# A change to a kernel

A Trainium2 kernel in raw Bass. Each change is traced through the code before it is run; then its result is given, and at the end why.

## The inputs

From the reference program:

~~~python
D_MODEL = 1024
BATCH = 1
SEQ = 256
DEPTH = 2
HEAD_DIM = 64
MOBA_HEADS = 8
MOBA_BLOCK = 256
MOBA_TOPK = 3
SB_HEADS = 8
MLA_HEADS = 8
MLA_Q_LORA = 256
MLA_KV_LORA = 128
MLA_NOPE = 64
MLA_ROPE = 32
MLA_V = 64
MLA_QK = MLA_NOPE + MLA_ROPE
ROPE_THETA = 500000.0
PARTIAL_ROT = HEAD_DIM // 4
Q_BLOCK = 128
D_FF = 2816
N_BRANCH = 3
BRANCH_W = 512
N_SUB = 3
EPS = 1e-6
MOBA_W = MOBA_HEADS * HEAD_DIM
SB_W = SB_HEADS * HEAD_DIM
SPLIT_1 = 3 * MOBA_W
SPLIT_2 = SPLIT_1 + 3 * SB_W
SPLIT_3 = SPLIT_2 + MLA_Q_LORA
SPLIT_4 = SPLIT_3 + MLA_KV_LORA
SPLIT_5 = SPLIT_4 + MLA_ROPE
N_IN = SPLIT_5 + N_BRANCH * D_MODEL
ROPE_THETA_2 = 10000.0
NORM_EPS = 1e-6
BIG = 1e9
NSA_HEADS = 8
NSA_KV_GROUPS = 2
NSA_HEADS_PER_GROUP = NSA_HEADS // NSA_KV_GROUPS
CMP_BLOCK = 32
CMP_STRIDE = 16
CMP_HIDDEN = 256
SLC_BLOCK = 64
SLC_TOPK = 16
WINDOW = 512
NSA_WIDTH = NSA_HEADS * HEAD_DIM
NSA_KV_WIDTH = NSA_KV_GROUPS * HEAD_DIM
DIFF_HEADS = 4
DIFF_QK_WIDTH = DIFF_HEADS * 2 * HEAD_DIM
def setup_inputs(seed=0):
    out = dict(first_inputs(seed))
    for name, value in second_inputs(seed + 1).items():
        if name != "x":
            out[name + "_2"] = value
    return out
def setup_inputs(seed=0):
    import zlib
    import numpy as np
    out = dict(_drawn_inputs(seed))
    spreads = {}
    factors = {'mla_q_norm': 4.281,
     'cmp_pos_k_2': 25.289,
     'cmp_k_w2_2': 2.675,
     'cmp_pos_v_2': 5.178,
     'diff_lq1_2': 4.712,
     'diff_lk1_2': 8.0,
     'diff_lq2_2': 3.483,
     'diff_lk2_2': 8.0,
     'diff_subln_2': 4.208,
     'sgu_norm_2': 8.0,
     'b_merge_2': 8.0,
     'sgu_b_2': 3.443,
     'ffn_norm_2': 2.92}
    for name, (base, spread) in spreads.items():
        noise = np.random.default_rng([zlib.crc32(name.encode()), seed]).standard_normal(out[name].shape)
        drawn = base * np.exp(spread * noise) if base else spread * noise
        out[name] = __import__('jax').numpy.asarray(drawn.astype(out[name].dtype))
    for name, factor in factors.items():
        out[name] = (out[name] * factor).astype(out[name].dtype)
    return out
~~~

## The kernel

This version passes the check below. Parts that the changes do not touch are left out, as marked.

~~~python
import math
from collections import Counter
from contextlib import ExitStack, contextmanager
import numpy as np
import concourse.bass as bass
from concourse import mybir
F32 = mybir.dt.float32
F32R = mybir.dt.float32r
I32 = mybir.dt.int32
ALU = mybir.AluOpType
ACT = mybir.ActivationFunctionType
AX = mybir.AxisListType
P = 128
S = 256
D = 1024
KD = D // P
DEPTH = 2
# ... lines 18 to 68 left out
LAYER1 = {
# ... lines 70 to 76 left out
    "bank_done": 8, "t2_ready": 27, "t_ready": 16, "tile_used": 105, "w_ready": 8, "x_ready": 9, "y_ready":
# ... lines 78 to 85 left out
    "tr_ready": 12,
# ... lines 87 to 89 left out
LAYER2 = {
    "a_ready": 11, "aux_out": 5, "aux_ready": 5, "cl_ready": 1, "cp_ready": 1, "cs_ready": 1, "ct_out": 1,
    "ct_ready": 2, "cx_ready": 1, "e_ready": 24, "fills": 32, "g_chunks": 11, "gates": 12, "gh_pre": 1,
    "gh_ready": 1, "gl_ready": 1, "gu_free": 11, "gb_ready": 11, "ga_ready": 11, "ub_ready": 11, "ua_ready": 11, "h_ready": 16, "hi_ready": 75, "hx_ready": 2,
    "lam_exp": 1, "lam_pre": 1, "lo_ready": 75, "m_free": 6, "merges": 6, "mh_ready": 2, "mix_done": 1,
    "ml_ready": 2, "o_ready": 20, "odt_ready": 4, "oh_ready": 4, "ol_ready": 1, "p_ready": 20, "pairs": 8,
    "part_ready": 4, "pj_out": 32, "pt_ready": 20, "raw_full0": 25, "raw_full1": 25, "raw_full2": 25,
# ... lines 97 to 108 stand in the diff
ADA_BESIDE_2 = {"ada_used": 4, "ada_full0": 2, "ada_full1": 2}
class Tally:
# ... lines 111 to 118 left out
    def counts(self, name):
        self.n[name] += 1
        return self.sems[name], UNIT.get(name, 1)
    def next(self, name, k=1):
        self.n[name] += k
        return self.sems[name], self.value(name, self.n[name])
# ... lines 125 to 129 left out
        before = Counter(self.n)
# ... lines 131 to 136 left out
        before = Counter(self.n)
# ... lines 138 to 146 left out
def build(nc, w, ada, xin, cin, posin, const_in, block1_in, par1_in, block2_in, norms2_in, final_in, out):
    ctx = ExitStack()
    with ctx:
# ... lines 150 to 156 left out
        hhi, hlo = hx[:, 0, :, :], hx[:, 1, :, :]
# ... lines 158 to 170 left out
        rstd = sb("rstd", [2, S])
# ... lines 172 to 176 left out
        norms2_all = sb("norms2_all", [DEPTH * 16])
        r_sums = sb("r_sums", [2, 2])
        x_sums = sb("x_sums", [2, 2])
        part = sb("part", [4])
        r_res = sb("r_res", [2])
        r_x = sb("r_x", [2])
# ... lines 183 to 196 left out
        ps = ctx.enter_context(nc.psum_tensor("ps", [P, 8, 512], F32))
# ... lines 198 to 206 left out
        def p1(layer, name, i=0, n=None):
            a, b = (layer * N_PAR1 + at for at in PAR1[name])
# ... lines 209 to 211 left out
        unit_x = set_a[:, 8:16, :].rearrange("p (t c) s -> p t (c s)", t=2)
        g_row = set_b[:, 4:8, :].rearrange("p c s -> p (c s)")
# ... lines 214 to 219 stand in the diff
        ident = c("ident")
# ... lines 221 to 227 stand in the diff
                 "rot_mla0", "rot_mla1", "rot_mla2", "rot_mla3",
                 "s_ready", "sm_ready", "e_ready", "p_ready", "t_ready", "pt_ready", "o_ready",
                 "yhi_ready", "y_ready",
                 "z_ready", "zm_ready", "l_ready", "sp_ready", "r_ready", "arg_ready", "w_ready",
                 "kr_ready", "m_free", "mh_ready", "ml_ready",
                 "aux_ready", "aux_out", "xb_ready", "cl_ready", "cs_ready", "cx_ready", "cp_ready",
# ... lines 234 to 236 left out
                 "xb32_ready", "hx_ready", "vq_ready", "odt_ready", "wt_ready"]
# ... lines 238 to 277 left out
        gate_sum = set_b[:, 0:2, :]
        up_sum = set_b[:, 2:4, :]
# ... lines 280 to 336 left out
        def _(sp):
# ... lines 338 to 406 left out
            at = DEPTH * B1_TILES + (DEPTH - 1) * B2_TILES
# ... lines 408 to 412 left out
            for i in (0, 1, 3):
                t, at = i // 2, slice(i % 2 * 512, i % 2 * 512 + 512)
# ... lines 415 to 418 left out
        def _(pe):
# ... lines 420 to 422 left out
            fresh_h = [False]
# ... lines 424 to 432 left out
            def tile():
                slot = T.n["lo_ready"] % RING
                pe.wait_ge(*T.next("lo_ready"))
                return slot
# ... lines 437 to 455 left out
                last.then_inc(*T.counts("tile_used"))
# ... lines 457 to 490 left out
                chunk(bank, slot, 1).then_inc(*T.counts("tile_used"))
# ... lines 492 to 508 left out
                last.then_inc(*T.counts("tile_used"))
# ... lines 510 to 512 left out
                    value_rows(slot, value_banks[t], t, 1).then_inc(*T.counts("tile_used" if t else "part_ready"))
# ... lines 514 to 520 left out
                last.then_inc(*T.counts("tile_used"))
# ... lines 522 to 524 left out
            def turn_rows(between=0):
                for t in range(2):
                    for c_ in range(2):
                        pe.wait_ge(*T.next("u1_ready" if (t, c_) == (1, 0) else "u_ready"))
                        for m in range(4 * c_, 4 * c_ + 4):
                            at = (m % 2) * S + t * P
# ... lines 531 to 571 left out
            def open_pair():
                k = T.n["pairs"]
                T.n["pairs"] += 1
                if k >= 1:
                    pe.wait_ge(*T.nth("y_ready", k))
# ... lines 577 to 652 left out
            def merge_branch(n, bank=6, between=lambda: None):
# ... lines 654 to 674 left out
                last.then_inc(*T.counts("tile_used"))
                if bank == 6:
# ... lines 677 to 682 stand in the diff
                                  [(hhi[:, 4 * lower + k, t * P:(t + 1) * P], hlo[:, 4 * lower + k, t * P:(t + 1) * P],
                                    whi[:, slot, k * 512:(k + 1) * 512], wlo[:, slot, k * 512:(k + 1) * 512])
                                   for k in range(4)], start=(lower == 0), stop=(lower == 1))
                pe.wait_ge(*T.next("ml_ready"))
                for c_ in range(2):
                    slot = tile()
                    rows(slot, 0, c_, 0)
                    rows(slot, 0, c_, 1).then_inc(*T.counts("tile_used"))
                pe.wait_ge(*T.next("ml_ready"))
                pe.wait_ge(*T.nth("pj_out", T.n["fills"]))
                wait_bank6()
                if gate is not None:
                    gate_row(gate)
# ... lines 696 to 702 stand in the diff
            def wide(bank, slot, k, i, first):
                mm(ps[:, bank + i, :].rearrange("p (a s) -> p a s", a=2),
                   whi[:, slot, k * 256 + i * P:k * 256 + (i + 1) * P], hx[:, :, k, :], start=first, stop=False)
            def narrow(bank, slot, k, i, end):
                return mm(ps[:, bank + i, 0:S], wlo[:, slot, k * 256 + i * P:k * 256 + (i + 1) * P], hhi[:, k, :],
                          start=False, stop=end)
            def features_fresh(bank):
                slot = tile()
                for k in range(KD):
                    pe.wait_ge(*T.next("h_ready"))
                    for i in range(2):
                        wide(bank, slot, k, i, k == 0)
# ... lines 715 to 720 stand in the diff
                for i in range(2):
                    for k in range(KD):
                        wide(bank, slot, k, i, k == 0)
                pe.wait_ge(*T.next("lo_ready"))
                for i in range(2):
# ... lines 726 to 737 stand in the diff
                pe.wait_ge(*T.next("a_ready"))
                if gate is not None:
                    gate_row(gate)
                for c_, t in ((0, 0), (1, 0), (0, 1), (1, 1)):
# ... lines 742 to 744 left out
                                        wlo[:, slot, cc * D + c_ * 512:cc * D + (c_ + 1) * 512]) for cc in range(2)],
                                      start=first, stop=end, skip=True)
# ... lines 747 to 754 stand in the diff
                    for parity in (1, 0):
                        gate_up()
                        down(parity)
                gate_up()
                down(1)
                down(0, end=True, gate=gate)
                if not more:
                    return
                keep_busy(34 if gate is not None else 18, 7)
                turn_rows(between=5 if gate is not None else 0)
                keep_busy(8, 2)
# ... lines 766 to 770 left out
            for layer in range(DEPTH):
                with T.layer(LAYER1):
# ... lines 773 to 794 left out
                    features(open_fill(), slot, width=128, chunks=1).then_inc(*T.counts("tile_used"))
# ... lines 796 to 799 left out
                    def beside_sticks(s):
                        if s == 0:
                            slot = tile()
                            bank = open_fill()
                            blocks(ps[0:96, bank, 0:S], [(whi[:, slot, k * 96:(k + 1) * 96],
                                                          wlo[:, slot, k * 96:(k + 1) * 96],
                                                          hhi[:, k, :], hlo[:, k, :]) for k in range(KD)])\
                                .then_inc(*T.counts("tile_used"))
                            weigh(moba, 6, "pt_ready")
                            wait_bank6()
                            pe.wait_ge(*T.next("sq_ready", 2))
# ... lines 811 to 817 left out
                        elif s == 2:
                            slot = tile()
                            wait_h(3)
                            for i in range(4):
# ... lines 822 to 829 left out
                                last.then_inc(*T.counts("tile_used" if i == 3 else "part_ready"))
                        elif s == 4:
# ... lines 832 to 840 left out
                            for t in range(2):
# ... lines 842 to 847 left out
                                last.then_inc(*T.counts("tile_used" if t == 1 else "part_ready"))
# ... lines 849 to 880 left out
            for layer in range(DEPTH):
                with T.layer(LAYER2):
# ... lines 883 to 890 left out
                        tokens(open_fill(), slot).then_inc(*T.counts("tile_used"))
                    slot = tile()
                    features(open_fill(), slot, width=128, chunks=1).then_inc(*T.counts("tile_used"))
# ... lines 894 to 911 left out
                            last.then_inc(*T.counts("tile_used"))
# ... lines 913 to 1001 left out
                    for i in range(2):
                        pe.wait_ge(*T.next("sq_ready"))
# ... lines 1004 to 1021 left out
                    merge_gate()
                    pe.wait_ge(*T.next("gl_ready"))
                    merge_branch(2)
# ... lines 1025 to 1031 stand in the diff
            A = nc.scalar.activation
            def split_high():
                k = T.n["hi_ready"]
                slot = k % RING
                act.wait_ge(*T.next(f"raw_full{slot}"))
                if k - (RING - 1) >= 1:
                    act.wait_ge(*T.nth("tile_used", k - (RING - 1)))
                A(whi[:, slot, :], raw[:, slot, :], ACT.Copy).then_inc(*T.counts("hi_ready"))
            def split_ahead():
                if T.n["hi_ready"] < T.n["tile_used"] + RING:
                    split_high()
            def tile_done(wait=True):
                split_ahead()
                if wait:
                    act.wait_ge(*T.next("tile_used"))
                else:
                    T.n["tile_used"] += 1
# ... lines 1049 to 1051 left out
            def take(dst, scale=1.0, rows=P):
                A(dst, taken(rows).rearrange("p (a s) -> p a s", a=2) if len(dst.shape) == 3 else taken(rows),
                  ACT.Copy, scale=scale).then_inc(*T.counts("pj_out"))
# ... lines 1055 to 1058 left out
            def take_second(dst):
                act.wait_ge(*T.nth("tile_used", T.n["tile_used"]))
# ... lines 1061 to 1064 left out
            def squares(src, n, ready, dst=None):
                for j in range(n // 2):
                    if ready:
                        act.wait_ge(*T.next(ready))
                    A((sq if dst is None else dst)[:, 2 * j:2 * j + 2, :], src[:, 2 * j:2 * j + 2, :], ACT.Square)\
                        .then_inc(*T.counts("sq_ready"))
# ... lines 1071 to 1074 left out
            def root(n=1, bank=6):
# ... lines 1076 to 1078 left out
                A(rstd[:, 0:n, :], rstd[:, 0:n, :], ACT.Exp, scale=-0.5).then_inc(*T.counts("rstd_ready"))
# ... lines 1080 to 1086 left out
            def row_root(sums, t, col, dst, ready, after=None):
                act.drain()
                if after:
                    act.wait_ge(*T.next(after))
                A(part[:, col:col + 1], sums[:, t, 1:2], ACT.Ln, bias=part[:, col:col + 1], scale=1.0 / D)
                act.drain()
                A(dst[:, t:t + 1], part[:, col:col + 1], ACT.Exp, scale=-0.5).then_inc(*ready)
            def x_square(t, c_):
                act.wait_ge(*T.next("x_ready"))
                add_square(x[:, t, side(c_)], t, c_, x_sums)
                if c_ == 0:
                    first_half(x_sums, t, 2 + t)
            def result_square(t, c_):
                add_square(ps[:, 2 * t + c_, :], t, c_, r_sums).then_inc(*T.counts("bsq_ready"))
                if c_ == 0:
                    first_half(r_sums, t, t)
            def unit_rows(order, more=True):
# ... lines 1104 to 1111 left out
                A(unit_x[:, 1, side(0)], x[:, 1, side(0)], ACT.Copy, scale=r_x[:, 1:2]).then_inc(*T.counts("u1_ready"))
            def sublayer_end(plain, order, dones, midway=None, more=True):
                if plain:
                    for i, name in enumerate(dones):
                        T.n[name] += 1
                        if i == 1 and midway:
                            midway()
                    unit_rows(order[0:3], more)
                    return
                for i, (t, c_) in enumerate(order):
                    act.wait_ge(*T.next(dones[i]))
                    result_square(t, c_)
                    if c_ == 1:
                        row_root(r_sums, t, t, r_res, T.counts("gb_rms" if t else "ga_rms"))
                    if i == 1 and midway:
                        midway()
                unit_rows(((0, 0), (0, 1), (1, 0)))
            def sublayer_begin(gain, shift=None, new_gain=True):
                if new_gain:
                    act.wait_ge(*T.next("mods_ready"))
                for m in range(KD):
                    if m % 2 == 0:
                        act.wait_ge(*T.next("tr_ready"))
                    src = ps[:, H_BANK[m // 2], m % 2 * S:(m % 2 + 1) * S]
                    if shift is None:
                        A(hhi[:, m, :], src, ACT.Copy, scale=gain[:, m:m + 1]).then_inc(*T.counts("t2_ready"))
                        continue
                    for dst in (h32, hhi) if m >= HI_BY_SCALAR else (h32,):
                        last = A(dst[:, m, :], src, ACT.Identity, scale=gain[:, m:m + 1], bias=shift[:, m:m + 1])
                    last.then_inc(*T.counts("t2_ready"))
            def pair_taken(dst, n_units):
                T.n["o_ready"] += n_units
                act.wait_ge(*T.nth("o_ready", T.n["o_ready"]))
                A(dst, ps[:, 3, 0:S], ACT.Copy).then_inc(*T.counts("yhi_ready"))
            def exps(ins, u, t0):
# ... lines 1147 to 1149 left out
                for i, (a, b) in enumerate(((0, 128), (128, 384))):
                    last = A(bufB[:, u % 2, a:b], bufA[:, u % 2, a:b], ACT.Exp, bias=nmax[:, u % 2, i:i + 1],
                             scale=-1.0, accum_out=esum[:, u % 2, i:i + 1])
                last.then_inc(*T.counts("e_ready"))
            def turned(ins, u, o0):
# ... lines 1155 to 1158 left out
                A(bufC[:, u % 2, :], ps[:, bank, 0:384], ACT.Copy).then_inc(*T.counts("pt_ready"))
# ... lines 1160 to 1206 left out
            def gate(i, columns, later):
# ... lines 1208 to 1212 left out
                for j in range(2):
                    last = A(gs[:, 2 * i + j, :], bank[:, j * S:(j + 1) * S], ACT.Identity if later else ACT.Tanh,
                             scale=0.5, bias=columns[:, j:j + 1])
# ... lines 1216 to 1238 left out
            def merged_part(half):
                act.wait_ge(*T.nth("m_free", T.n["gates"] // 2 - 1 + half))
                A(hhi[:, 4 * half:4 * half + 4, :], merged[:, 4 * half:4 * half + 4, :], ACT.Copy, scale=0.5)\
                    .then_inc(*T.counts("mh_ready"))
            def last_merge():
# ... lines 1244 to 1246 left out
                        tile_done(False)
                T.n["gates"] += 2
# ... lines 1249 to 1259 stand in the diff
            def ffn(plain, more=True):
                def gate_up():
                    tile_done()
                    if T.n["sil_ready"] >= 1:
                        act.wait_ge(*T.nth("gu_free", T.n["sil_ready"]))
                    A(gate_sum, ps[:, 4:6, S:2 * S], ACT.Copy).then_inc(*T.counts("gb_ready"))
                    split_ahead()
                    act.wait_ge(*T.next("ga_ready"))
                    A(gate_sum, gate_sum, ACT.Silu).then_inc(*T.counts("sil_ready"))
                    act.wait_ge(*T.next("tile_used"))
                    A(up_sum, ps[:, 6:8, S:2 * S], ACT.Copy).then_inc(*T.counts("ub_ready"))
                gate_up()
                gate_up()
                tile_done(False)
                with T.loop((NJ - 3) // 2, FFN_BODY):
                    for _ in range(2):
                        gate_up()
                        tile_done(False)
                gate_up()
                use_ln_exp()
                last_tile_done(more)
                T.n["tile_used"] += 1
                last_tile_done(more)
                sublayer_end(plain, ALONG, ("bank_done", "bank_done", "bank_done", "tile_used"), more=more)
# ... lines 1284 to 1304 left out
            for t, c_ in ALONG:
                A(unit_x[:, t, side(c_)], x[:, t, side(c_)], ACT.Copy, scale=r_x[:, t:t + 1])\
                    .then_inc(*T.counts("u1_ready" if (t, c_) == (1, 0) else "u_ready"))
            T.n["hi_ready"] += 1
            T.n["raw_full1"] += 1
            for layer in range(DEPTH):
                with T.layer(LAYER1):
                    sublayer_begin(modf[:, 0, 8:16], modf[:, 0, 0:8])
                    if layer == 0:
                        act.wait_ge(sems["raw_full1"], 16)
                        A(whi[:, 1, :], raw[:, 1, :], ACT.Copy).then_inc(sems["hi_ready"], 1)
# ... lines 1316 to 1340 left out
                    A(cq_raw[:, 2, :], taken()[:, 0:S], ACT.Copy).then_inc(*T.counts("pj_out"))
# ... lines 1342 to 1344 left out
                    def beside_sticks(s):
                        if s == 0:
# ... lines 1347 to 1349 left out
                            A(kr, ps[64:96, 4 + T.n["pj_out"] % 2, 0:S], ACT.Copy).then_inc(*T.counts("pj_out"))
                            for i in range(3):
                                act.wait_ge(*T.next("t2_ready"))
# ... lines 1353 to 1372 left out
                    A(sq[:, 0:2, :], cq_raw[:, 0:2, :], ACT.Square).then_inc(*T.counts("sq_ready"))
                    A(sq[:, 2, :], cq_raw[:, 2, :], ACT.Square).then_inc(*T.counts("sq_ready"))
# ... lines 1375 to 1384 left out
                    split_ahead()
                    turned(mla, 6, o0)
                    pair_taken(yhi[:, 0, 2, :], 2)
                    turned(mla, 7, o0)
                    merge_step(1, 2, 0)
# ... lines 1390 to 1396 stand in the diff
                with T.layer(LAYER2):
                    sublayer_begin(norms2_all[:, 16 * layer:16 * layer + 8], None, False)
# ... lines 1399 to 1412 left out
                    for i in range(2):
# ... lines 1414 to 1422 left out
                        act.wait_ge(*T.next("xb32_ready"))
                        A(xhi[i][:, 0:480], xb32[i], ACT.Copy).then_inc(*T.counts("hx_ready"))
                    tile_done()
                    A(gT[0:24, :], taken(24)[:, 0:S], ACT.Tanh, scale=0.5).then_inc(*T.counts("pj_out"))
                    def aux(dst, src):
                        act.wait_ge(*T.next("aux_ready"))
                        A(dst, src, ACT.Copy).then_inc(*T.counts("aux_out"))
# ... lines 1430 to 1498 left out
                    act.wait_ge(*T.next("y_ready", 8))
# ... lines 1500 to 1510 left out
                    A(rsum[:, 0, :], rsum[:, 0, :], ACT.Exp, scale=-0.5).then_inc(*T.counts("vr_ready"))
# ... lines 1512 to 1523 left out
                    A(yhi[:, 0, :, :], set_b[:, 0:4, :], ACT.Copy).then_inc(*T.counts("gh_ready"))
# ... lines 1525 to 1528 left out
                    T.n["gates"] += 12
                    merged_part(0)
# ... lines 1531 to 1538 stand in the diff
        @block.vector
        def _(v):
            T = Tally(v, sems)
            tt, ts, stt = nc.vector.tensor_tensor, nc.vector.tensor_scalar, nc.vector.scalar_tensor_tensor
            def over(ap, n, axis=1):
                shape = list(ap.shape)
                shape.insert(axis, n)
                return ap.unsqueeze(axis).broadcast_to(shape)
# ... lines 1547 to 1549 left out
            def split_low():
                slot = T.n["lo_ready"] % RING
                v.wait_ge(*T.next("hi_ready"))
                tt(wlo[:, slot, :], raw[:, slot, :], whi[:, slot, :].bitcast(F32), ALU.subtract)\
                    .then_inc(*T.counts("lo_ready"))
            def tile_done(wait=True):
                if T.n["lo_ready"] < T.n["tile_used"] + RING:
                    split_low()
                if wait:
                    v.wait_ge(*T.next("tile_used"))
                else:
                    T.n["tile_used"] += 1
            def ada_unit(out_ap):
                slot = T.n["ada_used"] % 2
                v.wait_ge(*T.next(f"ada_full{slot}"))
                nc.vector.tensor_tensor_reduce(adat[:, slot, :], adat[:, slot, :], cact[:, :], 1.0, 0.0,
                                               ALU.mult, ALU.add, out_ap).then_inc(*T.counts("ada_used"))
            def shift_scale(layer, s):
                v.drain()
                tt(modf[:, s, 0:16], modc[:, s, 0:16], p1(layer, "ada_b", 24 * s, 16), ALU.add)
                v.drain()
                stt(out=modf[:, s, 8:16], in0=modf[:, s, 8:16], scalar=1.0, in1=p1(layer, "norm_pre", 8 * s, 8),
                    op0=ALU.add, op1=ALU.mult)
                v.drain()
            def gate_of(layer, s, weight):
                v.drain()
                tt(modf[:, s, 16:24], modc[:, s, 16:24], p1(layer, "ada_b", 24 * s + 16, 8), ALU.add)
                v.drain()
                stt(out=modf[:, s, 16:24], in0=modf[:, s, 16:24], scalar=1.0, in1=p1(layer, "norm_post", 8 * s, 8),
                    op0=ALU.add, op1=ALU.mult)
                if weight != 1.0:
                    v.drain()
                    ts(modf[:, s, 16:24], modf[:, s, 16:24], weight, None, ALU.mult)
                v.drain()
# ... lines 1584 to 1587 left out
            def gated(t, c_):
                v.wait_ge(*T.next("bsq_ready"))
                tt(res[:, t, side(c_)], ps[:, 2 * t + c_, :], g_row[:, side(c_)], ALU.mult)
            def add_result(t, ready):
                v.drain()
                v.wait_ge(*T.next(ready))
                for c_ in range(2):
                    last = stt(out=x[:, t, side(c_)], in0=res[:, t, side(c_)], scalar=r_res[:, t:t + 1],
# ... lines 1596 to 1605 stand in the diff
                last = x[:, 1, side(1)]
                nc.vector.tensor_tensor_reduce(res[:, 1, side(1)], last, last, 1.0, 0.0, ALU.mult, ALU.add,
                                               x_sums[:, 1, 1:2]).then_inc(*T.counts("xsq_ready"))
            def unit_rows():
                for t, c_ in ((0, 0), (0, 1), (1, 1)):
                    if (t, c_) != (0, 1):
                        v.wait_ge(*T.next("x_rms"))
                    ts(unit_x[:, t, side(c_)], x[:, t, side(c_)], r_x[:, t:t + 1], None, ALU.mult)\
                        .then_inc(*T.counts("u_ready"))
            def take_gate():
                v.wait_ge(*T.next("grow_out"))
                nc.vector.tensor_copy(g_row, ps[:, 4:6, :].rearrange("p b s -> p (b s)"))
# ... lines 1618 to 1620 left out
            def sublayer_end(plain, order, dones, more=True):
                if not more:
                    for i, (t, c_) in enumerate(order):
                        add_plain(t, c_, dones[i])
                        if i == 2:
                            v.wait_ge(*T.next("x_rms"))
                            v.wait_ge(s_fnorm, 16)
                            final(0, 0)
                    square_last()
                    final(0, 1)
                    v.wait_ge(*T.next("x_rms"))
                    final(1, 0)
                    final(1, 1)
                    return
                if plain:
                    for i, (t, c_) in enumerate(order):
                        add_plain(t, c_, dones[i])
                else:
                    for name in dones:
                        T.n[name] += 1
                    v.drain()
                    for t, c_ in order:
                        gated(t, c_)
                        if c_:
                            add_result(t, "gb_rms" if t else "ga_rms")
                square_last()
                unit_rows()
            def sublayer_begin(gain=None):
                for m in range(KD):
                    if gain is not None:
                        if m % 2 == 0:
                            v.wait_ge(*T.next("t2_ready", 2))
                        stt(out=hlo[:, m, :], in0=ps[:, H_BANK[m // 2], m % 2 * S:(m % 2 + 1) * S],
                            scalar=gain[:, m:m + 1], in1=hhi[:, m, :].bitcast(F32), op0=ALU.mult,
                            op1=ALU.subtract).then_inc(*T.counts("h_ready"))
                        continue
                    v.wait_ge(*T.next("t2_ready"))
                    if m < HI_BY_SCALAR:
                        nc.vector.tensor_copy(hhi[:, m, :], h32[:, m, :])
                        v.drain()
# ... lines 1661 to 1666 stand in the diff
                v.nop().then_inc(*T.counts("gcol_ready"))
            def rope(plain, turned, dst, cos, sin, ready):
                v.wait_ge(*T.next(ready))
                tt(turned, turned, sin, ALU.mult)
                tt(plain, plain, cos, ALU.mult)
                v.drain()
                tt(dst, plain, turned, ALU.add).then_inc(*T.counts("rope_done"))
# ... lines 1674 to 1703 left out
            def pair_low(n, pair):
                v.wait_ge(*T.next("yhi_ready"))
                tt(ylo[:, n % 2, pair, :], ps[:, 3, 0:S],
                   yhi[:, n % 2, pair, :].bitcast(F32), ALU.subtract).then_inc(*T.counts("y_ready"))
# ... lines 1708 to 1724 left out
            def whole_taken(u, o0):
                v.wait_ge(*T.nth("o_ready", o0 + u + 1))
                nc.vector.tensor_copy(od[:, u, :], ps[:, 3, 0:S]).then_inc(*T.counts("y_ready"))
            def sticks(n, beside):
                w0 = T.n["w_ready"]
                for s in range(HEADS + 3):
# ... lines 1731 to 1742 left out
                    if 1 <= s <= HEADS:
                        u = s - 1
                        v.wait_ge(*T.next("l_ready"))
                        stt(out=bufB[:, u % 2, :], in0=bufA[:, u % 2, :], scalar=0.0, in1=bufB[:, u % 2, :],
                            op0=ALU.max, op1=ALU.add).then_inc(*T.counts("sp_ready"))
# ... lines 1748 to 1752 left out
            def merge_step(k, n, half, later=False, at=gs, bank=6):
# ... lines 1754 to 1766 left out
                else:
                    stt(out=at, in0=at, scalar=1.0, in1=branch, op0=ALU.add, op1=ALU.mult)
                    v.drain()
                    tt(m, m, at, ALU.add).then_inc(*T.counts("m_free"))
# ... lines 1771 to 1773 left out
            def merged_part(half):
                v.wait_ge(*T.next("mh_ready"))
                a, b = 4 * half, 4 * half + 4
                stt(out=hlo[:, a:b, :], in0=merged[:, a:b, :], scalar=0.5, in1=hhi[:, a:b, :].bitcast(F32),
                    op0=ALU.mult, op1=ALU.subtract)\
                    .then_inc(*T.counts("ml_ready"))
            def last_merge(beside=lambda half: None):
# ... lines 1781 to 1783 left out
                merge_step(1, 2, 1)
                merged_part(0)
# ... lines 1786 to 1799 stand in the diff
            def ffn(ada_units=0, after=lambda: None, more=True, plain=False, own_gate=None):
                chunk = [0]
                modulations = modc[:, :, :].rearrange("p a b -> p (a b)")
                def unit(i, own):
                    if own is not None:
# ... lines 1805 to 1807 left out
                def ada(step, turn=None, count=ada_units):
                    def units():
# ... lines 1810 to 1812 left out
                        at = 16 + 3 * step if ada_units == 3 else 2 * (step - 2)
                        if turn is not None:
                            at = turn * (2 * ada_units) + at
                        nc.vector.tensor_copy(modulations[:, bass.ds(at, count)], adac[:, 0:count])
                        v.drain()
                    if ada_units == 0 or (ada_units == 2 and turn is None):
                        return
                    units()
                def gate_up(own=None):
# ... lines 1822 to 1833 stand in the diff
                    parity = chunk[0] % 2
                    chunk[0] += 1
                    nc.vector.tensor_copy(yhi[:, parity, 0:2, :], a32)
                    v.drain()
# ... lines 1838 to 1843 stand in the diff
                ada(0)
                gate_up(own_gate if own_gate is None else own_gate + 3)
                tile_done(False)
                if own_gate is not None:
# ... lines 1848 to 1850 left out
                with T.loop((NJ - 3) // 2, {**FFN_BODY, **extra}) as turn:
                    for i in range(2):
                        gate_up()
# ... lines 1854 to 1858 left out
                T.n["tile_used"] += 1
# ... lines 1860 to 1862 left out
                sublayer_end(plain, ALONG, ("bank_done", "bank_done", "bank_done", "tile_used"), more)
# ... lines 1864 to 1900 left out
            for layer in range(DEPTH):
                with T.layer(LAYER1):
# ... lines 1903 to 1942 left out
                    def beside_sticks(s):
                        if s == 0:
# ... lines 1945 to 1949 left out
                            for i in range(3):
                                g = p1(layer, "q_norm", i, 1) if i < 2 else p1(layer, "kv_norm")
                                stt(out=set_a[:, 4 + i, :], in0=cq_raw[:, i, :], scalar=g, in1=rstd[:, i // 2, :],
                                    op0=ALU.mult, op1=ALU.mult).then_inc(*T.counts("t2_ready"))
                            v.drain()
                            for i in range(3):
                                v.wait_ge(*T.next("hh_ready"))
                                tt(smalllo[:, i * S:(i + 1) * S], set_a[:, 4 + i, :],
                                   smallhi[:, i * S:(i + 1) * S].bitcast(F32), ALU.subtract)\
                                    .then_inc(*T.counts("h_ready"))
# ... lines 1960 to 1993 left out
                    norms(mla, 7, None)
                    pair_low(2, 2)
# ... lines 1996 to 2002 stand in the diff
                        gate_of(layer, 2, 0.5)
                        new_gate()
                        if more:
                            shift_scale(layer + 1, 0)
                            v.nop().then_inc(sems["mods_ready"], 1)
                    ffn(ada_units=2 if more else 0, after=last_gate, own_gate=18)
            v.wait_ge(*T.next("tab_ready"))
            cos2, sin2 = tables2[:, 0, :], tables2[:, 1, :]
            for layer in range(DEPTH):
                with T.layer(LAYER2):
# ... lines 2013 to 2015 left out
                    def rope_copy(i):
# ... lines 2017 to 2021 left out
                        tt(turned, turned, scaled, ALU.add).then_inc(*T.counts("rope_done"))
# ... lines 2023 to 2037 left out
                    for kind in range(2):
# ... lines 2039 to 2044 left out
                        last.then_inc(*T.counts("xb32_ready"))
# ... lines 2046 to 2049 left out
                    for i in range(2):
# ... lines 2051 to 2053 left out
                        tt(xlo[i][:, 0:480], xb32[i], xhi[i][:, 0:480].bitcast(F32), ALU.subtract)\
                            .then_inc(*T.counts("xb_ready"))
# ... lines 2056 to 2073 left out
                    tt(l15, l15, over(cml[:, 0, :], N_CMP, 2), ALU.subtract).then_inc(*T.counts("cs_ready"))
# ... lines 2075 to 2087 left out
                    tt(l30, l30, over(c("cmask01"), HEADS), ALU.mult).then_inc(*T.counts("cp_ready"))
# ... lines 2089 to 2128 left out
                    tt(rsum[:, 0, :], esum[:, :, 0], esum[:, :, 1], ALU.add).then_inc(*T.counts("vsum_ready"))
# ... lines 2130 to 2153 left out
                    tt(set_b[:, 0:4, :], set_b[:, 0:4, :], u_act, ALU.mult).then_inc(*T.counts("gh_pre"))
# ... lines 2155 to 2157 left out
                    merge_step(2, 1, 0, at=gates_at(1, 0))
                    v.wait_ge(*T.next("gh_ready"))
                    tt(ylo[:, 0, :, :], set_b[:, 0:4, :], yhi[:, 0, :, :].bitcast(F32), ALU.subtract)\
                        .then_inc(*T.counts("gl_ready"))
                    merge_step(0, 2, 1)
                    merge_step(2, 1, 1, at=gates_at(1, 1))
                    merge_step(1, 2, 1)
                    merge_step(2, 2, 0)
                    merged_part(0)
# ... lines 2167 to 2174 stand in the diff
            g.memset(idle[:, :].bitcast(F32), 1.0).then_inc(s_idle, 1)
            g.dma_start(par1_all[:, :], par1_in).then_inc(s_load, 16)
            g.dma_start(norms2_all[:, :], norms2_in[:, 0:16 * DEPTH]).then_inc(s_load, 16)
# ... lines 2178 to 2199 left out
            g.wait_ge(sems["mix_done"], DEPTH)
# ... lines 2201 to 2257 left out
def weight_tiles(inp):
# ... lines 2259 to 2263 left out
    def ffn(wg, wu, wd):
        def down(j):
            put(slab(wd[256 * j:256 * j + 256], 0, D))
        for j in range(NJ):
            put(slab(wg, 256 * j))
            put(slab(wu, 256 * j))
            if j >= 1:
                down(j - 1)
        down(NJ - 1)
# ... lines 2273 to 2302 left out
        last = inp["mix_w_branch"][l, 2]
# ... lines 2304 to 2310 left out
    for l in range(DEPTH):
# ... lines 2312 to 2320 left out
        def gate(b, half, i):
# ... lines 2322 to 2390 left out
~~~

## The check

Each version is built for the chip and then run in the instruction-level simulator with its race detector on. The run must end, and the outputs must be finite and agree with the reference within bounds. A version can fail by a data race, a semaphore race, a deadlock, NaN or inf, wrong values, a read of memory that it has not written, or a refusal by the build. The simulator fills memory that was never written with NaN and refuses most reads of bytes that still belong to an earlier tile. The race detector takes semaphore waits and drains, with what follows from them, as order. Queue order serves between TensorE's matmuls and transposes, except in the row-tile case below; on another engine it does not order a compute instruction's write after an earlier compute instruction's read, whatever the distance. It also counts as data races, when nothing orders them, two engines on one PSUM bank and 32-partition quadrant, reads included; two matmuls from different row tiles of one tiling mode into one bank and quadrant; and two Pool instructions in which different Q7 cores both read or both write the same 16 partitions, the cores being counted from each operand's start partition. A wait on an engine's compute instruction covers its earlier compute instructions. Most reads of SBUF or PSUM bytes last written under another tensor's name are refused, padding included.

## Change 1, to the kernel above

~~~diff
--- before.py
+++ after.py
@@ -97,12 +97,14 @@
     "rope_done": 8, "rot_in0": 2, "rot_in1": 2, "rot_in2": 2, "rot_in3": 2, "rstd_ready": 2, "s_ready": 24, "sg_ready": 1, "sil_ready": 11,
     "sm_ready": 24, "sq_ready": 2, "stat_ready": 2, "bank_done": 5, "t2_ready": 16, "t_ready": 20,
     "tile_used": 75, "ug_ready": 1, "vq_ready": 1, "vr_ready": 1, "vs_ready": 1, "vsum_ready": 1, "wt_ready":
-    1, "x_ready": 6, "xb32_ready": 2, "xb_ready": 2, "y_ready": 8, "yhi_ready": 4,
-    "xsq_ready": 2,
-    "x_rms": 4,
-    "u_ready": 6,
-    "u1_ready": 2,
-    "tr_ready": 8}
+    1, "x_ready": 7, "xb32_ready": 2, "xb_ready": 2, "y_ready": 8, "yhi_ready": 4,
+    "xsq_ready": 1,
+    "x_rms": 2,
+    "u_ready": 3,
+    "u1_ready": 1,
+    "tr_ready": 8,
+    "rx_ready": 2,
+    "row_ready": 1}
 FFN_BODY = {"a_ready": 2, "g_chunks": 2, "gu_free": 2, "gb_ready": 2, "ga_ready": 2, "ub_ready": 2, "ua_ready": 2, "hi_ready": 6, "lo_ready": 6, "raw_full0": 2, "raw_full1": 2,
             "raw_full2": 2, "sil_ready": 2, "tile_used": 6}
 ADA_BESIDE_1 = {"ada_used": 6, "ada_full0": 3, "ada_full1": 3}
@@ -214,6 +216,8 @@
         h32 = merged
         HI_BY_SCALAR = 5
         H_BANK = (6, 7, 0, 1)
+        X_BANK = (0, 2, 1, 3)
+        root_row = rstd[:, 0, :]
         ACROSS = ((0, 0), (1, 0), (0, 1), (1, 1))
         ALONG = ((0, 0), (0, 1), (1, 0), (1, 1))
         final_row = adat[:, 0, :]
@@ -221,7 +225,7 @@
         stat = ps[:, 6, :].rearrange("p (c s) -> p c s", c=2)
         names = ["raw_full0", "raw_full1", "raw_full2", "hi_ready", "lo_ready", "tile_used",
                  "ada_full0", "ada_full1", "ada_used", "c_ready", "block1_over", "gt_ready", "first_used",
-                 "x_ready", "sq_ready", "bank_done", "bsq_ready", "ga_rms", "gb_rms", "xsq_ready", "x_rms", "u_ready", "u1_ready", "tr_ready",
+                 "x_ready", "sq_ready", "bank_done", "bsq_ready", "ga_rms", "gb_rms", "xsq_ready", "x_rms", "rx_ready", "row_ready", "u_ready", "u1_ready", "tr_ready",
                  "gcol_ready", "grow_out", "mods_ready", "stat_ready", "t2_ready", "hh_ready", "h_ready",
                  "sil_ready", "gu_free", "a_ready", "gb_ready", "ga_ready", "ub_ready", "ua_ready",
                  "pj_out", "rope_done", "rot_in0", "rot_in1", "rot_in2", "rot_in3", "rot_kr",
@@ -677,6 +681,19 @@
                     free6[0] = ("m_free", T.n["merges"])
             def wait_pairs():
                 pe.wait_ge(*T.nth("y_ready", T.n["pairs"]))
+            def turn_x(c_):
+                for t in range(2):
+                    pe.wait_ge(*T.next("x_ready"))
+                    for m in range(4 * c_, 4 * c_ + 4):
+                        at = (m % 2) * S + t * P
+                        last = nc.tensor.transpose(ps[:, X_BANK[m // 2], at:at + P], x[:, t, m * P:(m + 1) * P], ident)
+                        if t and m % 2:
+                            last.then_inc(*T.counts("tr_ready"))
+            def turn_roots():
+                pe.wait_ge(*T.next("rx_ready", 2))
+                for t in range(2):
+                    last = nc.tensor.transpose(ps[:, 0, t * P:(t + 1) * P], r_x[:, t:t + 1].broadcast_to([P, P]), ident)
+                last.then_inc(*T.counts("row_ready"))
             def output_projection(gate=None):
                 def rows(slot, lower, c, t):
                     return blocks(ps[:, 2 * t + c, :],
@@ -696,7 +713,11 @@
                 for c_ in range(2):
                     slot = tile()
                     rows(slot, 1, c_, 0).then_inc(*T.counts("bank_done"))
+                    if c_ and gate is None:
+                        turn_x(0)
                     rows(slot, 1, c_, 1).then_inc(*T.counts("tile_used"))
+                if gate is None:
+                    return
                 keep_busy(34 if gate is not None else 17, 7)
                 turn_rows(between=5 if gate is not None else 0)
                 keep_busy(8, 2)
@@ -715,6 +736,17 @@
                         last = narrow(bank, slot, k, i, k == KD - 1)
                 fresh_h[0] = False
                 return last
+            def features_of_x(bank):
+                slot = tile()
+                for k in range(KD):
+                    if k == 2:
+                        turn_x(1)
+                    pe.wait_ge(*T.next("h_ready"))
+                    for i in range(2):
+                        wide(bank, slot, k, i, k == 0)
+                        last = narrow(bank, slot, k, i, k == KD - 1)
+                fresh_h[0] = False
+                return last
             def features_wide(bank):
                 slot = T.n["lo_ready"] % RING
                 pe.wait_ge(*T.nth("hi_ready", T.n["lo_ready"] + 1))
@@ -726,12 +758,16 @@
                     for k in range(KD):
                         last = narrow(bank, slot, k, i, k == KD - 1)
                 return last
-            def gate_up():
+            def gate_up(of_x=False):
                 n = T.n["g_chunks"]
                 T.n["g_chunks"] += 1
                 for bank, summed in ((4, "ga_ready"), (6, "ua_ready")):
                     if n >= 1:
                         pe.wait_ge(*T.nth(summed, n))
+                    if of_x and fresh_h[0]:
+                        features_of_x(bank).then_inc(*T.counts("tile_used"))
+                        turn_roots()
+                        continue
                     (features_fresh if fresh_h[0] else features_wide)(bank).then_inc(*T.counts("tile_used"))
             def down(parity, first=False, end=False, gate=None):
                 slot = tile()
@@ -747,8 +783,8 @@
                         if end and not (t and c_):
                             last.then_inc(*T.counts("bank_done"))
                 last.then_inc(*T.counts("tile_used"))
-            def ffn(gate=None, more=True):
-                gate_up()
+            def ffn(gate=None, more=True, of_x=False):
+                gate_up(of_x)
                 gate_up()
                 down(0, first=True)
                 with T.loop((NJ - 3) // 2, FFN_BODY):
@@ -1025,7 +1061,7 @@
                     merge_branch(2, 4)
                     output_projection()
                     fresh_h[0] = True
-                    ffn(more=layer < DEPTH - 1)
+                    ffn(more=layer < DEPTH - 1, of_x=True)
         @block.scalar
         def _(act):
             T = Tally(act, sems)
@@ -1249,11 +1285,33 @@
                 merged_part(0)
                 tile_done(False)
                 merged_part(1)
-            def output_projection(plain):
+            def output_projection():
                 tile_done(False)
                 tile_done(False)
                 split_ahead()
-                sublayer_end(plain, ACROSS, ("bank_done", "tile_used", "bank_done", "tile_used"), split_ahead)
+                sublayer_end(False, ACROSS, ("bank_done", "tile_used", "bank_done", "tile_used"), split_ahead)
+            def pieces_of_x(c_, gain):
+                for m in range(4 * c_, 4 * c_ + 4):
+                    if m % 2 == 0:
+                        act.wait_ge(*T.next("tr_ready"))
+                    A(hhi[:, m, :], ps[:, X_BANK[m // 2], m % 2 * S:(m % 2 + 1) * S], ACT.Copy, scale=gain[:, m:m + 1])\
+                        .then_inc(*T.counts("t2_ready"))
+            def output_projection_and_h(gain):
+                tile_done(False)
+                tile_done(False)
+                split_ahead()
+                T.n["bank_done"] += 2
+                x_square(0, 0)
+                T.n["tile_used"] += 1
+                split_ahead()
+                x_square(1, 0)
+                pieces_of_x(0, gain)
+                x_square(0, 1)
+                x_square(1, 1)
+                T.n["tile_used"] += 1
+                pieces_of_x(1, gain)
+                for t in range(2):
+                    row_root(x_sums, t, 2 + t, r_x, T.counts("rx_ready"))
             def last_tile_done(more):
                 if more:
                     split_ahead()
@@ -1390,7 +1448,7 @@
                     pair_taken(yhi[:, 0, 3, :], 2)
                     last_merge()
                     use_ln_exp()
-                    output_projection(False)
+                    output_projection()
                     sublayer_begin(modf[:, 2, 8:16], modf[:, 2, 0:8])
                     ffn(False)
             for layer in range(DEPTH):
@@ -1531,8 +1589,7 @@
                     tile_done(False)
                     merged_part(1)
                     use_ln_exp()
-                    output_projection(True)
-                    sublayer_begin(norms2_all[:, 16 * layer + 8:16 * layer + 16], None, False)
+                    output_projection_and_h(norms2_all[:, 16 * layer + 8:16 * layer + 16])
                     ffn(True, layer < DEPTH - 1)
             act.wait_ge(s_final, 3)
             act.dma_start(out[:, 1, side(0)], res[:, 1, side(0)]).then_inc(s_out, 16)
@@ -1596,10 +1653,10 @@
                                in1=x[:, t, side(c_)], op0=ALU.mult, op1=ALU.add)
                     if (t, c_) != (1, 1):
                         last.then_inc(*T.counts("x_ready"))
-            def add_plain(t, c_, done):
+            def add_plain(t, c_, done, signal_last=False):
                 v.wait_ge(*T.next(done))
                 last = tt(x[:, t, side(c_)], x[:, t, side(c_)], ps[:, 2 * t + c_, :], ALU.add)
-                if (t, c_) != (1, 1):
+                if (t, c_) != (1, 1) or signal_last:
                     last.then_inc(*T.counts("x_ready"))
             def square_last():
                 v.drain()
@@ -1661,6 +1718,12 @@
                     tt(hlo[:, m, :], h32[:, m, :], hhi[:, m, :].bitcast(F32), ALU.subtract)\
                         .then_inc(*T.counts("h_ready"))
                 split_low()
+            def lows_of_x(pair, gain):
+                v.wait_ge(*T.next("t2_ready", 2))
+                for m in (2 * pair, 2 * pair + 1):
+                    stt(out=hlo[:, m, :], in0=ps[:, X_BANK[m // 2], m % 2 * S:(m % 2 + 1) * S],
+                        scalar=gain[:, m:m + 1], in1=hhi[:, m, :].bitcast(F32), op0=ALU.mult,
+                        op1=ALU.subtract).then_inc(*T.counts("h_ready"))
             def new_gain():
                 v.nop().then_inc(*T.counts("mods_ready"))
             def new_gate():
@@ -1786,14 +1849,29 @@
                 merge_step(2, 2, 1, at=last_gates)
                 merged_part(1)
                 beside(1)
-            def output_projection(plain, after=lambda: None):
+            def output_projection(after):
                 after()
                 tile_done(False)
                 tile_done(False)
-                if not plain:
-                    take_gate()
+                take_gate()
                 split_low()
-                sublayer_end(plain, ACROSS, ("bank_done", "tile_used", "bank_done", "tile_used"))
+                sublayer_end(False, ACROSS, ("bank_done", "tile_used", "bank_done", "tile_used"))
+            def output_projection_and_h(gain):
+                tile_done(False)
+                tile_done(False)
+                split_low()
+                add_plain(0, 0, "bank_done")
+                add_plain(1, 0, "tile_used")
+                add_plain(0, 1, "bank_done")
+                lows_of_x(0, gain)
+                add_plain(1, 1, "tile_used", True)
+                for pair in range(1, 4):
+                    lows_of_x(pair, gain)
+                split_low()
+            def take_roots():
+                v.wait_ge(*T.next("row_ready"))
+                nc.vector.tensor_copy(root_row, ps[:, 0, 0:S])
+                v.drain()
             def last_tile_done(more):
                 if more:
                     split_low()
@@ -1822,12 +1900,19 @@
                     v.drain()
                     tile_done(False)
                     v.wait_ge(*T.next("gb_ready"))
-                    tt(gate_sum, gate_sum, ps[:, 4:6, 0:S], ALU.add).then_inc(*T.counts("ga_ready"))
+                    last = tt(gate_sum, gate_sum, ps[:, 4:6, 0:S], ALU.add)
+                    if plain:
+                        v.drain()
+                        last = tt(gate_sum, gate_sum, over(root_row, 2), ALU.mult)
+                    last.then_inc(*T.counts("ga_ready"))
                     unit(0, own)
                     tile_done(False)
                     v.wait_ge(*T.next("ub_ready"))
                     tt(up_sum, up_sum, ps[:, 6:8, 0:S], ALU.add).then_inc(*T.counts("ua_ready"))
                     v.drain()
+                    if plain:
+                        tt(up_sum, up_sum, over(root_row, 2), ALU.mult)
+                        v.drain()
                     v.wait_ge(*T.next("sil_ready"))
                     tt(a32, gate_sum, up_sum, ALU.mult).then_inc(*T.counts("gu_free"))
                     v.drain()
@@ -1838,6 +1923,8 @@
                     tt(ylo[:, parity, 0:2, :], a32, yhi[:, parity, 0:2, :].bitcast(F32), ALU.subtract)\
                         .then_inc(*T.counts("a_ready"))
                     unit(1, own)
+                if plain:
+                    take_roots()
                 gate_up(own_gate)
                 if own_gate is not None:
                     unit(2, own_gate)
@@ -1996,7 +2083,7 @@
                     merge_step(1, 2, 0)
                     pair_low(2, 3)
                     last_merge(lambda half: last_modulation(16 + half))
-                    output_projection(False, lambda: (gate_of(layer, 1, 1.0), new_gate(), shift_scale(layer, 2), new_gain()))
+                    output_projection(lambda: (gate_of(layer, 1, 1.0), new_gate(), shift_scale(layer, 2), new_gain()))
                     sublayer_begin()
                     more = layer < DEPTH - 1
                     def last_gate():
@@ -2167,8 +2254,7 @@
                     merge_step(2, 2, 1, at=late, bank=4)
                     merged_part(1)
                     v.nop().then_inc(*T.counts("mix_done"))
-                    output_projection(True)
-                    sublayer_begin(norms2_all[:, 16 * layer + 8:16 * layer + 16])
+                    output_projection_and_h(norms2_all[:, 16 * layer + 8:16 * layer + 16])
                     ffn(more=layer < DEPTH - 1, plain=True)
         @block.gpsimd
         def _(g):
~~~

### Trace

1. The hunks in order.
 - LAYER2 counts: x_ready 6→7, xsq_ready 2→1, x_rms 4→2, u_ready 6→3, u1_ready 2→1; tr_ready stays 8; rx_ready 2 and row_ready 1 are new.
 - X_BANK = (0, 2, 1, 3) and root_row = rstd[:, 0, :], [128, 256].
 - names gains rx_ready and row_ready.
 - PE: turn_x, turn_roots; output_projection calls turn_x(0) before the last rows and returns early when gate is None; features_of_x; gate_up(of_x); ffn(of_x).
 - ScalarE: pieces_of_x, output_projection_and_h, which replace squares, unit rows and sublayer_begin.
 - VectorE: add_plain signal_last, lows_of_x, output_projection_and_h, take_roots, and multiplications by root_row in gate_up when plain.

2. Arithmetic. Formerly h = x·r·gain. Now hhi + hlo = x·gain, and r per token multiplies the gate and up sums. Token runs along the free dimension of [feature, token] sums, so a row of r on all partitions is needed. The transpose of r_x[:, t:t+1] broadcast to [128, 128] has in[p, j] = r[p], so out[j, p] = r[t·128 + p] on every partition. That is the needed row. SiLU is applied by ScalarE after ga_ready, hence after the scaling. The value is right.

3. Who is gate None? Layer 1 presumably calls output_projection with a gate (take_gate waits for grow_out), and LAYER2 calls it with none. The diff's LAYER2 call is output_projection(), so the early return falls only there. It drops turn_rows, which consumed u_ready 3 and u1_ready 1 and gave tr_ready 4.

4. Counts in LAYER2. x_ready: VectorE adds in the projection: (0,0), (1,0), (0,1), (1,1) signalled, 4; the ffn end gives 3. Total 7. PE waits: turn_x(0) 2, turn_x(1) 2, so 4 of 7. Does PE's Tally then mismatch? T.layer's details are left out, but the engine waiting on a subset occurs already: PE formerly waited on no x_ready. Within a layer PE asks for values 1 to 4 over the layer's base, and those are the projection's. ScalarE: x_square four times, then three in the ffn end, 7. xsq_ready 1, x_rms 2, u_ready 3, u1_ready 1 come from the ffn end alone. tr_ready: turn_x gives 2 banks per call, 4, and the ffn's turn_rows 4, total 8. t2_ready: 8 in the projection and 8 at the sublayer begin, 16. rx_ready 2, row_ready 1. bank_done 5: 2 + 3. All agree.

5. Does the missing ffn end in the last layer (more False) matter? That held before as well: sublayer_end signals there and the short counts come last. No new wait follows.

6. Projection order on PE. For c_=0: rows t=0 (bank 0, bank_done 1), rows t=1 (bank 2, tile_used A). For c_=1: rows t=0 (bank 1, bank_done 2), turn_x(0), rows t=1 (bank 3, tile_used B). VectorE: add (0,0) after bank_done 1, (1,0) after tile_used A, (0,1) after bank_done 2. turn_x(0) waits x_ready 1 and 2, writes banks X_BANK[0], X_BANK[1] = 0, 2. Bank 0 was read by add (0,0), bank 2 by add (1,0), both complete at x_ready 2.
 - In turn_x the loop is t outer, m inner; at t=0 only x_ready 1 is held, and m 0..3 writes banks 0 and 2. Bank 2 is still being read by VectorE add (1,0), which signals x_ready 2, not yet waited for. At t=0, m=2 writes ps[:, 2, 0:128], m=3 writes ps[:, 2, 256:384].
 - Is bank 2 free by another wait? add_plain(1,0) waits for tile_used A, then reads ps[:, 2, :] . PE's wait is x_ready ≥ base+1 only. X_BANK = (0, 2, 1, 3): m//2 = 1 gives index 1, bank 2.

7. Can that order come from elsewhere? Between rows(slot,1,0,1) and turn_x(0), PE waits only in tile() for lo_ready and x_ready 1. tile() for the c_=1, lower=1 slot: VectorE's split_low. In its output_projection_and_h VectorE runs tile_done(False) twice, split_low, then add (0,0), (1,0), (0,1). The split_low calls come before the adds. The next split_low is after the lows. Thus no lo_ready value beyond the adds is needed by PE here: the ring has RING slots (three, raw_full0..2), and the fourth projection tile must be split before the adds, otherwise PE's bank_done 2 could not occur. So nothing orders add (1,0)'s read of bank 2 before PE's transposes at t=0, m=2.

8. Is the write really a hazard in the simulator? The transpose writes all 128 partitions of bank 2. VectorE's read of bank 2 covers 512 columns on the same partitions. The Trainium skill's page on PSUM says any two engines on one bank and quadrant at once collide, reads included. Also the overwrite would precede the read of ps[:, 2, 0:128], a write-after-read with no order. The detector judges by waits, so timing does not hide it. PE's time between: rows(1,1,0) is many matmuls, and in time add (1,0) probably ends first, but no wait says so.

9. Does the x_ready value already cover it? T.next("x_ready") with t=0 gives base+1, signalled by add (0,0). The instruction add (1,0) follows add (0,0) on VectorE, and a wait on an instruction covers only earlier ones. Another possible cover is ScalarE through hi_ready: its x_square(0,0) waits x_ready 1, then split_ahead, whose hi_ready feeds VectorE's later split_low, unconsumed by PE at this point. It covers no add (1,0).

10. turn_x(1), second half: t=0 waits x_ready 3, writes banks 1 and 3; add (1,1) reads bank 3 and signals x_ready 4. Here PE has waited for h_ready at k=0 and 1; lows_of_x(0) precedes add (1,1) on VectorE, so h_ready 2 does not cover it. At t=0, m=6 writes bank 3, with x_ready 3 only. The same shape of fault occurs a second time, and here in time too: VectorE does the two lows, then waits for tile_used B, then adds bank 3 while PE runs features for k=0, 1. PE is at k=2 once h_ready 2 came, so PE's transposes into bank 3 may truly meet the add.

11. Other places. turn_roots writes bank 0 after the k loop; h_ready 8 covers VectorE's and ScalarE's reads of it. root_row sits in rstd, last used by earlier root calls, ordered by the chain through h and row_ready. take_roots waits row_ready, copies bank 0 and drains; down(first) writes bank 0 only after a_ready, so that closes. row_root waits are fed by x_square and drains. The broadcast over(root_row, 2) inserts axis 1, [128, 2, 256], matching gate_sum; the scaled tt sits behind a drain. x read by PE transposes is F32 with ident, as turn_rows does with unit_x. No deadlock appears: VectorE's lows_of_x(0) needs t2_ready 2, needing tr_ready 1, which turn_x(0) gives before the last rows.

12. Weighing. The counts balance and the arithmetic holds. The unordered pair is transpose into bank 2 (t=0, m=2) against add_plain(1, 0)'s read of bank 2, with bank 3 repeating it. This is independent of the schedule for a detector that takes only waits and drains, so a data race is the forecast.

Verdict before the run: it fails with a data race (chance of passing: 6 in 100).

### Result

The version failed with a data race.

~~~text
PsumBankConflict: PSUM bank conflict (core 0): DVE READ(ps) and the earlier PE WRITE(ps) both use PSUM bank 2, partitions 0-31, and nothing orders them: the earlier instruction is PE instruction #9848 and engine DVE is only synchronized with PE instructions through #9832.
Prior Instruction I-9470 :  PE Matmult out=[dt.float32@ps_set+1280:[[4096, 128], [1, 128]]] in=[dt.float32@const_set:[[579, 128], [1, 128]], dt.float32@x_set+384:[[2048, 128], [1, 128]]] start_tensor_calc=True stop_tensor_calc=True is_transpose=True tile_size=(128, 128) tile_position=(0, 0) 
Current Instruction I-18379 : DVE TensorTensor wait:S[tile_used]>=251 out=[dt.float32@x_set+1024:[[2048, 128], [1, 512]]] in=[dt.float32@x_set+1024:[[2048, 128], [1, 512]], dt.float32@ps_set+1024:[[4096, 128], [1, 512]]] op=AluOpType.add  update:S[x_ready]++1
~~~

## Trying a fix

Steps 6 and 10 found it. PE #9848 writes `ps_set+1280` from `x_set+384`: `turn_x(0)`, t=0, m=3, bank 2. I-18379 is `add_plain(1, 0, "tile_used")`. Both adds must end before either bank is overwritten; waiting for two `x_ready` counts first also mends bank 3.

~~~diff
--- before.py
+++ after.py
@@ -683,6 +683,6 @@
                 pe.wait_ge(*T.nth("y_ready", T.n["pairs"]))
             def turn_x(c_):
+                pe.wait_ge(*T.next("x_ready", 2))
                 for t in range(2):
-                    pe.wait_ge(*T.next("x_ready"))
                     for m in range(4 * c_, 4 * c_ + 4):
                         at = (m % 2) * S + t * P
~~~

Every transpose now follows both adds that read its banks, and the four counts taken per layer stay the same. No cycle arises: `tile_used` for bank 2 precedes `turn_x(0)`, and the one for bank 3 precedes `turn_x(1)`, while `lows_of_x(0)` needs only the first `tr_ready`. The remaining risk is a fault hidden behind this one, in the broadcast transpose, in `rstd` or in left-out lines; a pass is likelier. Chance of passing: 82 in 100.

The patched version passed the check.

The pass confirms that the hoisted wait removes the race and that nothing behind it fails in the simulator; the patched version was not run on a chip. The hoisted wait cures both calls. "Both adds must end before either bank is overwritten" is too strong: banks 0 and 1 need their own add alone, so that overlap is given up. `lows_of_x(0)` also needs two `x_ready` counts, through ScalarE's `x_square(1, 0)`. Bank 3 had no run of its own.

## Why change 1 failed

The deciding rule, that two engines on one bank and quadrant need an order, is in the check, the message and the Trainium skill's page on PSUM. By that page the hardware does not arbitrate or stall: overlap raises `PSUM_COLLISION`. By the code, a write that lands first gives the add transposed x for the projection.

The earlier kernel's PE waited in `turn_rows` for `u_ready` and `u1_ready`, which follow the adds.

The trace in hindsight. The forecast was right, by the reported cause. Step 6 decided it, and step 7 closed the `lo_ready` route. What closes that route is the order of VectorE's code. Step 7's added reason, that the fourth tile must be split before the adds for `bank_done` 2 to occur, is too strong, since `bank_done` 2 gates only add (0,1).

Step 8's "in time add (1,0) probably ends first" was a guess that the message does not bear out: it calls the PE write "the earlier" instruction and the DVE read the current one.

Step 10's second fault is real in the code: m=7 at t=0 writes bank 3 as m=6 does, before the fourth count. No run shows it alone, and the patched version lacks it.

The pass of the patched version settles the doubts on counts and arithmetic in the simulator. Step 11's claim about earlier uses of `rstd` rested partly on left-out lines.

To carry over. When transposes reuse PSUM banks that another engine still drains, map each loop trip to the banks it writes and check that the waits made by then, on that trip or earlier, cover the last reader of each bank, not only the producer of the trip's input.
